# A change to a kernel

A Trainium2 kernel in Tile. Each change is traced through the code before it is run; then its result is given, and at the end why.

## The inputs

From the reference program:

~~~python
D_MODEL = 1024
BATCH = 1
SEQ = 256
DEPTH = 1
CHUNK = 64
HEAD_DIM = 64
N_BRANCH = 4
BRANCH_WIDTH = D_MODEL // N_BRANCH
CONV_WIDTH = 3
SC_WIDTH = BRANCH_WIDTH
SB_HEADS = BRANCH_WIDTH // HEAD_DIM
SB_WIDTH = SB_HEADS * HEAD_DIM
SB_BLOCK = 128
RW_HEADS = BRANCH_WIDTH // HEAD_DIM
RW_WIDTH = RW_HEADS * HEAD_DIM
RW_DECAY_LORA = 64
RW_A_LORA = 64
RW_GATE_LORA = 128
RW_GN_EPS = 64e-5
RW_DECAY_SCALE = math.exp(-0.5)
SG_GROUPS = 4
SG_WIDTH = BRANCH_WIDTH
SG_GROUP_WIDTH = SG_WIDTH // SG_GROUPS
SG_CHUNK = 128
D_FF = ((8 * D_MODEL // 3 + 127) // 128) * 128
RMS_EPS = 1e-6
LN_EPS = 1e-5
SC_OFF = 0
SB_OFF = SC_OFF + 3 * SC_WIDTH
RW_OFF = SB_OFF + 3 * SB_WIDTH
RW_COLS = 3 * RW_WIDTH + RW_DECAY_LORA + RW_A_LORA + RW_GATE_LORA
SG_OFF = RW_OFF + RW_COLS
GATE_OFF = SG_OFF + 2 * SG_WIDTH
IN_COLS = GATE_OFF + N_BRANCH * D_MODEL
DEPTH_2 = 2
N_A = DEPTH_2 // 2
N_B = DEPTH_2 - N_A
MIX_WIDTH = D_MODEL
MEM_LEN = 256
MEM_HEADS = 4
SWA_KV_HEADS = 4
EPS = 1e-6
def setup_inputs(seed=0):
    out = dict(first_inputs(seed))
    for name, value in second_inputs(seed + 1).items():
        if name != "x":
            out[name + "_2"] = value
    return out
def setup_inputs(seed=0):
    import zlib
    import numpy as np
    out = dict(_drawn_inputs(seed))
    spreads = {}
    factors = {'gate_b': 3.319,
     'rw_w2': 3.731,
     'rw_a0': 6.818,
     'rw_k_k': 8.0,
     'rw_k_a': 6.116,
     'rw_gn_g': 6.726,
     'rw_gn_b': 8.0,
     'sg_ln_g': 8.0,
     'sg_ln_b': 29.939,
     'sg_b': 5.686,
     'norm_mix_2': 4.231,
     'pool_scale_2': 4.195,
     'kv_norm_2': 8.0,
     'k_norm_2': 21.74,
     'q_norm_2': 22.258,
     'mem_norm_2': 8.0,
     'mem_q_norm_2': 8.0,
     'mem_k_norm_2': 8.0,
     'sinks_2': 64.0,
     'norm_mlp_2': 5.162}
    for name, (base, spread) in spreads.items():
        noise = np.random.default_rng([zlib.crc32(name.encode()), seed]).standard_normal(out[name].shape)
        drawn = base * np.exp(spread * noise) if base else spread * noise
        out[name] = jnp.asarray(drawn.astype(out[name].dtype))
    for name, factor in factors.items():
        out[name] = (out[name] * factor).astype(out[name].dtype)
    return out
~~~

## The kernel

This version passes the check below. Parts that the changes do not touch are left out, as marked.

~~~python
import math
from contextlib import ExitStack
import numpy as np
import concourse.bass as bass
from concourse import mybir
F32 = mybir.dt.float32
F32R = mybir.dt.float32r
I32 = mybir.dt.int32
AF = mybir.ActivationFunctionType
ALU = mybir.AluOpType
AX = mybir.AxisListType
P = 128
T = 256
D = 1024
KT = D // P
NFF = 2816 // P
NFF2 = 4096 // P
CH = 64
RMS_EPS = 1e-6
# ... lines 20 to 27 left out
SLOPES = [2.0 ** (-8.0 * (h + 1) / 12.0) for h in range(12)]
def _constants():
    s = np.arange(P)[:, None]
    t = np.arange(P)[None, :]
    same = (s // CH) == (t // CH)
# ... lines 33 to 46 left out
    swa = [(f"bias{h}", -SLOPES[h] * np.concatenate([prev, cur], 1)) for h in range(12)]
# ... lines 48 to 63 left out
    tt = np.arange(P)
# ... lines 65 to 71 left out
    offs, cols, at = {}, [], 0
# ... lines 73 to 77 left out
    return offs, np.ascontiguousarray(np.concatenate(cols, axis=1))
# ... lines 79 to 94 left out
def build(tc, I, out):
    nc = tc.nc
    stepping = [False]
    class Pinned:
        def __init__(self, engine):
            self.engine = engine
# ... lines 101 to 108 left out
    V, S, G, TE = nc.vector, nc.scalar, nc.gpsimd, Pinned(nc.tensor)
    ctx = ExitStack()
    def pool(name, psum=False):
# ... lines 112 to 115 left out
    def nm(base):
        uid[0] += 1
        return f"{base}_{uid[0]}"
    cp = ctx.enter_context(pool("cp"))
    wp = ctx.enter_context(pool("wp"))
    ap8 = ctx.enter_context(pool("ap8"))
    sp = ctx.enter_context(pool("sp"))
    ps = ctx.enter_context(pool("ps", psum=True))
    def psum_mm():
        return ps.tile([P, 512], F32, name=nm("mm"), tag="mm", bufs=3)
# ... lines 126 to 151 stand in the diff
        return tc.high_priority(offset=40)
    def ft(x, k):
        return x[k] if isinstance(x, list) else x[:, k]
    side = []
    def tick():
        stepping[0] = True
        for entry in list(side):
            entry[2] += entry[1]
            while entry[2] >= 1 and entry in side:
                entry[2] -= 1
                if next(entry[0], entry) is entry:
                    side.remove(entry)
        stepping[0] = False
    def beside(g, wait=0, rate=0.5):
        entry = [g, rate, 1 - rate * (1 + wait)]
        side.append(entry)
        return entry
    def finish(*entries):
        for entry in entries or list(side):
            if entry in side:
                side.remove(entry)
                for _ in entry[0]:
                    pass
# ... lines 175 to 208 stand in the diff
        return V.tensor_tensor(out=o, in0=a, in1=b, op=op)
    def ts(o, a, s1, s2=None, op0=ALU.mult, op1=None):
        if s2 is None:
            V.tensor_scalar(out=o, in0=a, scalar1=s1, scalar2=None, op0=op0)
        else:
            return V.tensor_scalar(out=o, in0=a, scalar1=s1, scalar2=s2, op0=op0, op1=op1)
    def squares(x, f="M", pin=False):
        acc = scr([P, T], "ssa", f)
        for k in range(KT):
            sq = acc if k == 0 else scr([P, T], "ssq", f)
            i = S.activation(out=sq, in_=ft(x, k), func=AF.Square)
            if k:
                tt(acc, acc, sq, ALU.add)
            elif pin:
                late(i)
        return acc
    def token_sums(o, acc):
        for j in range(2):
            TE.matmul(o[:, j : j + 1], acc[:, j * P : j * P + P], ones[:, 0:1], start=True, stop=True)
        return o
    def power(r, z=None):
        G.tensor_tensor(out=r, in0=r if z is None else z, in1=mhalf[:, : r.shape[-1]], op=ALU.pow)
    def mean_sq(sqs, f="M", dst=None):
# ... lines 232 to 248 stand in the diff
        o = psum(f) if o is None else o
        for j in range(2):
            TE.matmul(o[:, at + 2 * j : at + 2 * j + 2], sq[:, j * P : j * P + P], bones[:, 0:P:64],
# ... lines 252 to 278 left out
    def pvec(name, a=0, b=None):
        lo, hi = PV[name]
        return pv[:, lo + a : hi if b is None else lo + b]
# ... lines 282 to 286 left out
    o = psum_mm()[:, :T]
    for _ in range(7):
        TE.matmul(o, cold[:, :P], cold, start=True, stop=True)
    ph1 = ExitStack()
    m1 = ph1.enter_context(pool("m1"))
    def mt(shape, name, dt=F32, tag=None, bufs=1):
# ... lines 293 to 310 stand in the diff
        yield
        yield
        power(rtok, mean_sq(sqs, "B"))
        yield
        spread_sb(rtok, rs, "B")
    beside(input_norm(), 0, 1.0)
# ... lines 317 to 321 left out
    def shifted(b, o):
        zq[b] = q2("zl", "A")
        for j in range(2):
            n = 2 * b + j
            z = scr([P, T], "zr")
            with urgent():
                tt(z, o[j], rs)
# ... lines 329 to 335 stand in the diff
            wlo = q2("wlo", "A")
            nc.sync.dma_start(out=wlo, in_=I["lora"])
            CM = load_const(m1, "cm")
            CI = load_const(m1, "ci")
        shifted(b, o)
# ... lines 341 to 347 stand in the diff
        sgx = scr([P, T], "sgx", "A")
        S.activation(out=sgx, in_=xx[:, 1], func=AF.Sigmoid)
        th = scr([P, T], "th", "A")
        S.activation(out=th[0:64], in_=xx[0:64, 0], func=AF.Tanh)
        yield
        ow, oa, og_ = psum("A"), psum("A"), psum("A")
# ... lines 354 to 374 left out
        kkr, sq = q2("kkr", "A"), q2("sq", "A")
        for j in range(2):
            S.mul(kkr[:, j], k2_[:, j], pvec("rw_k_k", j, j + 1))
        S.activation(out=sq, in_=kkr, func=AF.Square)
# ... lines 379 to 389 left out
        S.activation(out=ex, in_=ex, func=AF.Exp, scale=-DECAY)
        S.activation(out=flat(epos), in_=flat(scum), func=AF.Exp, scale=DECAY)
        S.activation(out=eneg, in_=scum, func=AF.Exp, scale=-DECAY)
        S.activation(out=gfac[:, 0:7], in_=gfac[:, 0:7], func=AF.Exp, scale=-DECAY)
# ... lines 394 to 445 left out
        for m in LEVELS:
            nb = P // (2 * m)
# ... lines 448 to 538 left out
        gnb, sq = q2("gnb", "A"), q2("sq", "A")
# ... lines 540 to 543 left out
        V.tensor_reduce(out=mean8, in_=heads(yt), op=ALU.add, axis=AX.X)
        ts(mean8, mean8, 1.0 / 64)
        tt(heads(yt), heads(yt), per_head(mean8), ALU.subtract)
        S.activation(out=sq, in_=yt, func=AF.Square)
        V.tensor_reduce(out=var8, in_=heads(sq), op=ALU.add, axis=AX.X)
# ... lines 549 to 562 left out
        both = lambda z: z.rearrange("p (o n) -> p o n", o=1).to_broadcast([P, 2, 256])
        yield
        tt(yt, yt, both(gnb[:, 0]))
        tt(sq, sq, both(gnb[:, 1]), ALU.add)
        tt(yt, yt, sq, ALU.add)
        yield
        o = psum("A")
        for j in range(2):
            for a in range(2):
# ... lines 572 to 585 stand in the diff
                with urgent():
                    S.activation(out=g, in_=og[j], func=AF.Sigmoid, bias=pvec("gate_b", 8 * br + n, 8 * br + n + 1))
# ... lines 588 to 594 stand in the diff
                    (V if br == 2 else G).tensor_tensor(out=merged[:, n], in0=merged[:, n], in1=g, op=ALU.add)
            tick()
    def scaled_keys(dst, z, gain, f):
        sq = scr([P, T], "ssq", f)
        S.activation(out=sq, in_=z, func=AF.Square)
# ... lines 600 to 618 left out
    mkv = [(cp.tile([P, 2, T], F32, name=f"mk{l}"), cp.tile([P, 2, 256], F32, name=f"mv{l}")) for l in range(2)]
    mmem, rmem = cp.tile([P, 2], F32, name="mmem"), cp.tile([P, 2], F32, name="rmem")
    hm = []
    def memory():
# ... lines 623 to 625 left out
        mem_k = lambda k: memT[k // 2][:, k % 2]
        for _ in range(4):
            yield
        sqs = squares([mem_k(k) for k in range(KT)], "B")
        yield
        yield
        yield
        power(rmem, mean_sq(sqs, "B", mmem))
# ... lines 634 to 670 stand in the diff
    nc.sync.dma_start(out=wm, in_=I["sgw"])
# ... lines 672 to 687 stand in the diff
            V.bn_stats(out=bst, in_=vg[:, n])
            mv = scr([P, 2], "mv", "B")
            V.bn_aggr(out=mv, in_=bst)
            ts(mv[:, 1:2], mv[:, 1:2], LN_EPS, op0=ALU.add)
            power(mv[:, 1:2])
# ... lines 693 to 698 left out
        for n in range(2):
            yield
            o = psum("B")
            for g in range(4):
                TE.matmul(o[64 * (g % 2) : 64 * (g % 2) + 64, (g // 2) * P : (g // 2) * P + P],
                          vg[:, n, 64 * g : 64 * g + 64], wm[:, g], start=True, stop=True)
            nt = slice(n * P, n * P + P)
# ... lines 706 to 720 stand in the diff
    G.memset(zero, 0.0)
# ... lines 722 to 740 stand in the diff
    def sb_weights(o, nh, nk):
        beta, keep, incl = (q2(n, "B", shape=(P, 512)) for n in ("beta", "keep", "incl"))
        S.activation(out=beta, in_=o, func=AF.Sigmoid, scale=0.125)
        S.activation(out=keep, in_=o, func=AF.Sigmoid, scale=-0.125)
        b3, k3 = (z.rearrange("p (h k) -> p h k", h=nh)[:, :, nk - P :] for z in (beta, keep))
# ... lines 746 to 760 left out
    def stick_breaking():
        o = psum("B")
        for j in range(2):
            for h in range(2):
                TE.matmul(o[:, (2 * j + h) * P : (2 * j + h + 1) * P], qbd[j][:, h, :P], kT_[:, j, :P],
                          start=True, stop=True)
        w = sb_weights(o, 4, P)
# ... lines 768 to 781 stand in the diff
            for h in range(2):
                TE.matmul(o[:, h * T : h * T + T], qbd[j][:, h, P:], kT_[:, j], start=True, stop=True)
# ... lines 784 to 787 left out
            o = psum("B")[:, :P]
            for h in range(2):
                c = slice((2 * j + h) * 64, (2 * j + h) * 64 + 64)
# ... lines 791 to 797 stand in the diff
    gated_output("sc", 0, True)
    gated_output("sg", 3)
    finish(sb)
    finish(rw)
    beside(memory(), 0, 1 / 2)
    gated_output("sb", 1)
# ... lines 804 to 831 stand in the diff
    bp = phb.enter_context(pool("bp"))
# ... lines 833 to 840 stand in the diff
        S.mul(a, o, tap(2))
        stt(a[:, 1:], o[:, : T - 1], tap(1), a[:, 1:])
# ... lines 843 to 892 stand in the diff
    def q_heads(p, z, f, bufs=2):
        qb = p.tile([P, 2, T], F32, name=nm("qb"), tag="qb" + f, bufs=bufs)
        G.memset(qb, 0.0)
        sq = p.tile([P, T], F32, name=nm("qsq"), tag="qsq" + f, bufs=bufs)
        S.activation(out=sq, in_=z, func=AF.Square)
        for a in range(2):
# ... lines 899 to 905 stand in the diff
        yield
        two = lambda y: y.rearrange("p (o a) -> p o a", o=2)
        mxs = scr([P, 4], "mxs", f)
        sc = p.tile([P, 2, 512], F32, name=nm("sc"), tag="sc" + f)
        raw, nks = [], []
# ... lines 911 to 932 left out
        for tb in range(2):
            for a in range(2):
                i = 2 * tb + a
                S.activation(out=sc[:, tb, a * nks[tb] : (a + 1) * nks[tb]], in_=raw[tb][:, a], func=AF.Exp,
                             scale=1.0 if swa is not None else r[:, i : i + 1], bias=neg[:, i : i + 1],
                             accum_out=den[:, i : i + 1])
# ... lines 939 to 961 left out
        for tb, pT in enumerate(pTs):
            nsb = nks[tb] // P
            for a in range(2):
                for s in range(nsb):
                    i = a * nsb + s
                    TE.matmul(oav[:, (2 * tb + a) * 64 : (2 * tb + a) * 64 + 64], pT[:, i * P : i * P + P],
                              vt[:, s, vh[a] * 64 : vh[a] * 64 + 64], start=(s == 0), stop=(s == nsb - 1))
        ot = p.tile([P, 4, 64], F32, name=nm("ot"), tag="ot" + f)
        tt(ot, oav[:, :256].rearrange("p (i c) -> p i c", i=4),
           rc.rearrange("p (i o) -> p i o", o=1).to_broadcast([P, 4, 64]))
        yield
# ... lines 973 to 1047 stand in the diff
        G.tensor_copy(inv[:, W0:], CQ("invw")[:, n : n + 1].to_broadcast([P, T - W0]))
        G.tensor_copy(inv[:, :W0], CQ("invc")[:, n * W0 : n * W0 + W0])
        o = psum_mm()
        parts = [(ws[0], slice(0, P))] if ws[0] == ws[1] else [(ws[a], slice(64 * a, 64 * a + 64)) for a in range(2)]
        for i, (w, ch) in enumerate(parts):
            for tb in range(2):
                band = bands[:, WINDOWS.index(w), tb * T : tb * T + T]
                for z in (uh, ul):
                    TE.matmul(o[:, i * T : i * T + T], z[:, tb, n * P : n * P + P], band,
                              start=(tb == 0 and z is uh), stop=(tb == 1 and z is ul))
        dd = scr([P, T], "dd")
# ... lines 1059 to 1090 stand in the diff
                yield
    beside(tiles((5, 4, 3, 2)))
    main_block(1)
    main_block(0)
    pool_product(1)
    tick()
# ... lines 1097 to 1144 stand in the diff
    qs = queries(0)
    for nb in range(3):
        both(windowed(nb, qs), 0)
# ... lines 1148 to 1170 stand in the diff
        return np.concatenate([v, v]).reshape(P, 1)
    def pairs(a, axis):
        n = a.shape[axis]
        head = lambda h: a[:, 64 * h : 64 * h + 64] if axis else a[64 * h : 64 * h + 64]
        parts = [head(h) for pr in SWA_PAIRS for h in pr]
        parts.append(a[:, 768:] if axis else a[768:])
# ... lines 1177 to 1202 stand in the diff
    A["sgb"] = np.ascontiguousarray(
        np.repeat(i["sg_b"][0].reshape(2, 2, 1, P), 64, axis=2).reshape(2, P, P).transpose(1, 0, 2))
    A["lngb"] = np.ascontiguousarray(
        np.broadcast_to(np.stack([i["sg_ln_g"][0], i["sg_ln_b"][0]]), (P, 2, 256)))
# ... lines 1207 to 1224 left out
def kernel(**inputs):
    import concourse.bacc as bacc
    import concourse.tile as tile
    from concourse.bass_utils import run_bass_kernel_spmd
    arrays = _host_arrays(inputs)
    nc = bacc.Bacc("TRN2", target_bir_lowering=False, num_devices=1)
    I = {
# ... lines 1232 to 1240 stand in the diff
~~~

## The check

Each version is built for the chip and then run in the instruction-level simulator with its race detector on. The run must end, and the outputs must be finite and agree with the reference within bounds. A version can fail by a data race, a semaphore race, a deadlock, NaN or inf, wrong values, a read of memory that it has not written, or a refusal by the build. The simulator fills memory that was never written with NaN and refuses most reads of bytes that still belong to an earlier tile. Tile gives a tile its slot at its first write; tiles of one tag take their slots in the order in which the code first writes them, while other ready work may be reordered; a deadlock over slots is found when the kernel is built. The race detector takes semaphore waits and drains, with what follows from them, as order. Queue order serves between TensorE's matmuls and transposes, except in the row-tile case below; on another engine it does not order a compute instruction's write after an earlier compute instruction's read, whatever the distance. It also counts as data races, when nothing orders them, two engines on one PSUM bank and 32-partition quadrant, reads included; two matmuls from different row tiles of one tiling mode into one bank and quadrant; and two Pool instructions in which different Q7 cores both read or both write the same 16 partitions, the cores being counted from each operand's start partition. A wait on an engine's compute instruction covers its earlier compute instructions. Most reads of SBUF or PSUM bytes last written under another tensor's name are refused, padding included.

## Change 1, to the kernel above

~~~diff
--- before.py
+++ after.py
@@ -126,26 +126,38 @@
     def psum(f):
         tag, n = {"M": ("sa", 3), "A": ("sa", 3), "B": ("sb", 2)}[f]
         return ps.tile([P, 512], F32, name=nm("ps"), tag=tag, bufs=n)
-    def t8(dt=F32, p=None, tag="a8", bufs=4):
-        return (p or ap8).tile([P, KT, T], dt, name=nm(tag), tag=tag, bufs=bufs)
+    def t8():
+        return ap8.tile([P, KT, T], F32, name=nm("a8"), tag="a8", bufs=4)
+    def tok8():
+        return ap8.tile([P, 2, D], F32, name=nm("a8"), tag="a8", bufs=4)
+    class Pair:
+        def __init__(self, h, l):
+            self.h, self.l = h, l
+        def __getitem__(self, i):
+            return Pair(self.h[i], self.l[i])
+    def pair(make):
+        return Pair(make(), make())
+    def pair8(p=None, tag="a8", bufs=4):
+        return pair(lambda: (p or ap8).tile([P, KT, T], F32R, name=nm(tag), tag=tag, bufs=bufs))
     def scr(shape, name, f="M", bufs=None):
         small = shape[-1] < 64
         tag = name if bufs else ("t" if small else "s") + f
         n = bufs or (16 if small else {"M": 6, "A": 6, "B": 4}[f])
         return sp.tile(shape, F32, name=nm(name), tag=tag, bufs=n)
-    def load_split(src, kt, tag="w", bufs=4, size=4):
-        raw = wp.tile([P, size, 256], F32, name=nm("raw"), tag=tag + "raw", bufs=bufs)
-        nc.sync.dma_start(out=raw[:, :kt], in_=src)
-        wh = wp.tile([P, size, 256], F32R, name=nm("wh"), tag=tag + "h", bufs=bufs)
-        wl = wp.tile([P, size, 256], F32R, name=nm("wl"), tag=tag + "l", bufs=bufs)
+    def load_split(src, kt, n=256, tag="w", bufs=4, size=1024):
+        raw = wp.tile([P, size], F32, name=nm("raw"), tag=tag + "raw", bufs=bufs)
+        wh = wp.tile([P, size], F32R, name=nm("wh"), tag=tag + "h", bufs=bufs)
+        wl = wp.tile([P, size], F32R, name=nm("wl"), tag=tag + "l", bufs=bufs)
+        m = kt * n
+        nc.sync.dma_start(out=raw[:, :m].rearrange("p (k n) -> p k n", n=n), in_=src)
         with tc.high_priority(offset=hp[0]):
-            S.copy(wh[:, :kt], raw[:, :kt])
-            V.tensor_tensor(out=wl[:, :kt], in0=raw[:, :kt], in1=wh[:, :kt].bitcast(F32), op=ALU.subtract)
-        return wh, wl
-    def mm3(o, ah, al, bh, bl, first, last):
-        TE.matmul(o, ah, bh, start=first, stop=False)
-        TE.matmul(o, ah, bl, start=False, stop=False)
-        TE.matmul(o, al, bh, start=False, stop=last)
+            S.copy(wh[:, :m], raw[:, :m])
+            V.tensor_tensor(out=wl[:, :m], in0=raw[:, :m], in1=wh[:, :m].bitcast(F32), op=ALU.subtract)
+        return Pair(*(z[:, :m].rearrange("p (k n) -> p k n", n=n) for z in (wh, wl)))
+    def mm3(o, a, b, first, last):
+        TE.matmul(o, a.h, b.h, start=first, stop=False)
+        TE.matmul(o, a.h, b.l, start=False, stop=False)
+        TE.matmul(o, a.l, b.h, start=False, stop=last)
     def late(ins):
         tc.keep_in_program_order(ins)
     def urgent():
@@ -175,34 +187,55 @@
     def both(gs, wait=0):
         for i, g in enumerate(gs):
             beside(g, wait + i)
-    def fm_block(src, xh, xl, kt=KT, pre=None, bank=psum_mm):
+    def fm_block(src, x, kt=KT, pre=None, bank=psum_mm, first_half=None):
         o = [bank()[:, :T] for _ in range(2)]
         n = 2 if pre else 4
         for a in range(0, kt, n):
             b = min(a + n, kt)
-            wh, wl = pre[a // n] if pre else load_split(src[:, a:b], b - a)
+            w = pre[a // n] if pre else load_split(src[:, a:b], b - a)
+            if a and first_half:
+                finish(first_half)
             for j in range(2):
                 c = slice(j * P, j * P + P)
                 for k in range(a, b):
-                    mm3(o[j], wh[:, k - a, c], wl[:, k - a, c], ft(xh, k), ft(xl, k), k == 0, k == kt - 1)
+                    mm3(o[j], w[:, k - a, c], ft(x, k), k == 0, k == kt - 1)
                 tick()
         return o
-    def tm_block(src, xh, xl):
+    def tm_block(src, x):
         o = [psum_mm()[:, :T] for _ in range(2)]
         for a in range(0, KT, 4):
-            wh, wl = load_split(src[:, a : a + 4], 4)
+            w = load_split(src[:, a : a + 4], 4)
             for j in range(2):
                 c = slice(j * P, j * P + P)
                 for k in range(a, a + 4):
-                    mm3(o[j], ft(xh, k)[:, c], ft(xl, k)[:, c], wh[:, k - a], wl[:, k - a], k == 0, k == KT - 1)
+                    mm3(o[j], ft(x, k)[:, c], w[:, k - a], k == 0, k == KT - 1)
                 tick()
         return o
-    def split(h, l, src):
-        S.copy(h, src)
-        V.tensor_tensor(out=l, in0=src, in1=h.bitcast(F32), op=ALU.subtract)
-    def split_scaled(h, l, src, g):
-        S.mul(h, src, g)
-        V.scalar_tensor_tensor(out=l, in0=src, scalar=g, in1=h.bitcast(F32), op0=ALU.mult, op1=ALU.subtract)
+    def wide_block(src, x, kt):
+        o = [psum_mm() for _ in range(2)]
+        for a in range(0, kt, 2):
+            w = load_split(src[:, a : a + 2], 2, 512)
+            for j in range(2):
+                c = slice(j * P, j * P + P)
+                for k in range(a, a + 2):
+                    mm3(o[j], ft(x, k)[:, c], w[:, k - a], k == 0, k == kt - 1)
+                tick()
+        return o
+    def features(h, ks, use, f="M"):
+        for k0 in ks[::2]:
+            o = psum(f)
+            for i in range(4):
+                k, j = k0 + i // 2, i % 2
+                TE.transpose(o[:, i * P : i * P + P], h[:, j, k * P : k * P + P], ident)
+            for k in (k0, k0 + 1):
+                use(k, o[:, (k - k0) * T : (k - k0) * T + T])
+            yield
+    def split(x, src):
+        S.copy(x.h, src)
+        V.tensor_tensor(out=x.l, in0=src, in1=x.h.bitcast(F32), op=ALU.subtract)
+    def split_scaled(x, src, g):
+        S.mul(x.h, src, g)
+        V.scalar_tensor_tensor(out=x.l, in0=src, scalar=g, in1=x.h.bitcast(F32), op0=ALU.mult, op1=ALU.subtract)
     def stt(o, a, sc, b, op0=ALU.mult, op1=ALU.add):
         return V.scalar_tensor_tensor(out=o, in0=a, scalar=sc, in1=b, op0=op0, op1=op1)
     def tt(o, a, b, op=ALU.mult):
@@ -232,17 +265,24 @@
         r = scr([P, 2], "msq", f) if dst is None else dst
         ts(r, token_sums(psum(f)[:, 0:2], sqs), 1.0 / D, RMS_EPS, ALU.mult, ALU.add)
         return r
-    def rstd_tok(sqs, f="M"):
-        r = mean_sq(sqs, f)
-        power(r)
-        return r
+    class TokenSums:
+        def __init__(self, name):
+            self.ss = cp.tile([P, 2, 2], F32, name=nm("ss" + name), tag="ss", bufs=3)
+        def add(self, z, j, cb):
+            sq = scr([P, 512], "sqw", bufs=1)
+            S.activation(out=sq, in_=z, func=AF.Square, accum_out=self.ss[:, j, cb : cb + 1])
+        def mean(self, dst=None):
+            r = scr([P, 2], "msq") if dst is None else dst
+            tt(r, self.ss[:, :, 0], self.ss[:, :, 1], ALU.add)
+            ts(r, r, 1.0 / D, RMS_EPS, ALU.mult, ALU.add)
+            return r
     def spread(r, f="M"):
         o = psum(f)[:, :T]
         for j in range(2):
             TE.matmul(o[:, j * P : j * P + P], r[:, j : j + 1].to_broadcast([P, P]), ident, start=True, stop=True)
         return o
     def spread_sb(r, dst=None, f="M"):
-        s = scr([P, T], "rstd", bufs=3) if dst is None else dst
+        s = scr([P, T], "rstd", bufs=1) if dst is None else dst
         S.copy(s, spread(r, f))
         return s
     def head_sums(sq, f, o=None, at=0):
@@ -293,18 +333,18 @@
         return m1.tile(shape, dt, name=nm(name), tag=tag or name, bufs=bufs)
     def q2(name, f, dt=F32, shape=(P, 2, T)):
         return m1.tile(list(shape), dt, name=nm(name), tag="q" + f, bufs={"A": 16, "B": 10}[f])
-    xT, xh, xl = t8(), t8(F32R), t8(F32R)
+    xT, xp = t8(), pair8()
     first = []
     w_first = I["w_in"][9]
     for q in range(4):
         nc.sync.dma_start(out=xT[:, 2 * q : 2 * q + 2], in_=I["xT"][:, 2 * q : 2 * q + 2])
         for k in (2 * q, 2 * q + 1):
-            split_scaled(xh[:, k], xl[:, k], xT[:, k], pvec("mix_norm_g", k, k + 1))
+            split_scaled(xp[:, k], xT[:, k], pvec("mix_norm_g", k, k + 1))
         first.append(load_split(w_first[:, 2 * q : 2 * q + 2], 2))
-    z_first = fm_block(w_first, xh, xl, pre=first, bank=lambda: psum("M"))
+    z_first = fm_block(w_first, xp, pre=first, bank=lambda: psum("M"))
     CB = load_const(cp, "cb")
     ident, bones, ones = CB("ident"), CB("bones"), CB("ones")
-    rtok, rs = cp.tile([P, 2], F32, name="rtok"), scr([P, T], "rstd", bufs=3)
+    rtok, rs = cp.tile([P, 2], F32, name="rtok"), scr([P, T], "rstd", bufs=1)
     def input_norm():
         sqs = squares(xT, pin=True)
         yield
@@ -329,7 +369,7 @@
             S.mul(zq[b][:, j], z, omu[:, n : n + 1])
             stt(zq[b][:, j, 1:], z[:, : T - 1], pvec("rw_mu", n, n + 1), zq[b][:, j, 1:])
     for b in (1, 0, 2):
-        o = fm_block(I["w_in"][6 + b], xh, xl)
+        o = fm_block(I["w_in"][6 + b], xp)
         if b == 1:
             finish()
             shifted(3, z_first)
@@ -341,7 +381,7 @@
     r2, k2_, v2, xx = zq
     yh = {}
     def y_pair(name, f):
-        yh[name] = (q2("yh" + name, f, F32R), q2("yl" + name, f, F32R))
+        yh[name] = pair(lambda: q2("y" + name, f, F32R))
         return yh[name]
     def rwkv():
         sig, av, gv = q2("sig", "A"), q2("av", "A"), q2("gv", "A")
@@ -572,14 +612,13 @@
                 TE.transpose(o[:, j * T + a * P : j * T + a * P + P], yt[:, a, j * P : j * P + P], ident)
         tt(flat(gv), flat(gv), o)
         yield
-        h_, l_ = y_pair("rw", "A")
-        split(h_, l_, gv)
+        split(y_pair("rw", "A"), gv)
         yield
     def gated_output(name, br, first=False):
-        bh, bl = yh[name]
+        b = yh[name]
         for nb in range(4):
-            og = fm_block(I["w_in"][12 + 4 * br + nb], nh, nl)
-            wh, wl = load_split(I["outs"][br, nb], 2, tag="o", bufs=2, size=2)
+            og = fm_block(I["w_in"][12 + 4 * br + nb], np_)
+            w = load_split(I["outs"][br, nb], 2, tag="o", bufs=2, size=512)
             for j in range(2):
                 n = 2 * nb + j
                 g = scr([P, T], "gate", bufs=4)
@@ -588,7 +627,7 @@
                 o = (psum("A") if br in (1, 2) else psum_mm())[:, :T]
                 for k in range(2):
                     c = slice(j * P, j * P + P)
-                    mm3(o, wh[:, k, c], wl[:, k, c], bh[:, k], bl[:, k], k == 0, k == 1)
+                    mm3(o, w[:, k, c], b[:, k], k == 0, k == 1)
                 with urgent():
                     tt(merged[:, n] if first else g, o, g)
                 if not first:
@@ -634,37 +673,36 @@
         for l in range(2):
             if l == 0:
                 t = [mt([P, 4, T], "mem", F32R, "at", 4) for _ in range(4)]
-                hm.append([[t[2 * i + k // 4][:, k % 4] for k in range(KT)] for i in range(2)])
+                hm.append([Pair(*(t[2 * i + k // 4][:, k % 4] for i in range(2))) for k in range(KT)])
             else:
                 t = [q2("mem", "A", F32R) for _ in range(8)]
-                hm.append([[t[4 * i + k // 2][:, k % 2] for k in range(KT)] for i in range(2)])
+                hm.append([Pair(*(t[4 * i + k // 2][:, k % 2] for i in range(2))) for k in range(KT)])
             for k in range(KT):
-                split_scaled(hm[l][0][k], hm[l][1][k], mem_k(k), pvec("mem_norm_2", 8 * l + k, 8 * l + k + 1))
+                split_scaled(hm[l][k], mem_k(k), pvec("mem_norm_2", 8 * l + k, 8 * l + k + 1))
                 yield
     def memory_keys(l):
-        o = fm_block(I["w_mkv"][l, 0], *hm[l])
+        o = fm_block(I["w_mkv"][l, 0], hm[l])
         return [scaled_keys(mkv[l][0][:, j], o[j], mem_gain[:, l : l + 1], "B") for j in range(2)]
     def memory_keys_norm(l, sqs):
         return together(*(normed_keys(mkv[l][0][:, j], sqs[j], "B", mmem) for j in range(2)))
     def memory_values(l):
-        o = tm_block(I["w_mkv"][l, 1], *hm[l])
+        o = tm_block(I["w_mkv"][l, 1], hm[l])
         for j in range(2):
             S.mul(mkv[l][1][:, j], o[j], rmem[:, j : j + 1])
     rw = beside(rwkv(), 0, 1.2 / 2)
     bsb, csb, cx, ac = (q2(n, "B") for n in ("bsb", "csb", "cx", "ac"))
     for dst, blk in ((bsb, 0), (csb, 1), (cx, 2)):
-        o = fm_block(I["w_in"][blk], xh, xl)
+        o = fm_block(I["w_in"][blk], xp)
         with urgent():
             for j in range(2):
                 tt(dst[:, j], o[j], rs)
-    h_, l_ = y_pair("sc", "B")
     tt(cx, cx, csb)
     for j in range(2):
         S.mul(ac[:, j], cx[:, j], pvec("sc_conv_w", 4 + j, 5 + j))
         stt(ac[:, j, 1:], cx[:, j, : T - 1], pvec("sc_conv_w", 2 + j, 3 + j), ac[:, j, 1:])
         stt(ac[:, j, 2:], cx[:, j, : T - 2], pvec("sc_conv_w", j, j + 1), ac[:, j, 2:])
     tt(ac, ac, bsb)
-    split(h_, l_, ac)
+    split(y_pair("sc", "B"), ac)
     sgb = mt([P, 2, P], "sgb")
     nc.sync.dma_start(out=sgb, in_=I["sgb"])
     wm, lngb = q2("sgw", "B", shape=(P, 4, P)), q2("lngb", "B")
@@ -672,16 +710,16 @@
     nc.sync.dma_start(out=lngb, in_=I["lngb"])
     tt(wm, wm, over(CM("tril"), 4))
     ug, vg = q2("ug", "B"), q2("vg", "B")
-    o = fm_block(I["w_in"][10], xh, xl)
+    o = fm_block(I["w_in"][10], xp)
     with urgent():
         for j in range(2):
             tt(ug[:, j], o[j], rs)
     S.activation(out=ug, in_=ug, func=AF.Gelu_apprx_tanh)
-    o = tm_block(I["w_in"][11], xh, xl)
+    o = tm_block(I["w_in"][11], xp)
     for j in range(2):
         S.activation(out=vg[:, j], in_=o[j], func=AF.Gelu_apprx_tanh, scale=rtok[:, j : j + 1])
     def spatial():
-        h_, l_ = y_pair("sg", "B")
+        y = y_pair("sg", "B")
         mvs = []
         for n in range(2):
             bst = scr([P, 6], "bst", "B")
@@ -706,15 +744,15 @@
             mx = scr([P, 2, P], "mx", "B")
             tt(mx, o[:, :T].rearrange("p (j t) -> p j t", j=2), sgb, ALU.add)
             tt(mx, mx, ug[:, :, nt])
-            split(h_[:, :, nt], l_[:, :, nt], mx)
+            split(y[:, :, nt], mx)
     sg = beside(spatial(), 0, 1.0)
-    nh, nl = t8(F32R), t8(F32R)
+    np_ = pair8()
     def normalised():
         for k in range(KT):
             xn = scr([P, T], "xr")
             nc.sync.dma_start(out=xn, in_=I["xT"][:, k])
             late(stt(xn, xn, pvec("mix_norm_g", k, k + 1), rs, ALU.mult, ALU.mult))
-            split(nh[:, k], nl[:, k], xn)
+            split(np_[:, k], xn)
             yield
     norm = beside(normalised(), 0, 0.8)
     zero = mt([P, 1], "zero")
@@ -722,19 +760,19 @@
     qbd = [q2("qbd", "B") for _ in range(2)]
     for z in qbd:
         G.memset(z, 0.0)
-    o = fm_block(I["w_in"][3], xh, xl)
+    o = fm_block(I["w_in"][3], xp)
     with urgent():
         for j in range(2):
             tt(qbd[j][0:64, 0], o[j][0:64], rs[0:64])
             tt(qbd[j][64:128, 1], o[j][64:128], rs[64:128])
     finish(sg)
     kT_ = q2("kT", "B")
-    o = fm_block(I["w_in"][4], xh, xl)
+    o = fm_block(I["w_in"][4], xp)
     with urgent():
         for j in range(2):
             tt(kT_[:, j], o[j], rs)
     vtm = q2("vtm", "B")
-    o = tm_block(I["w_in"][5], xh, xl)
+    o = tm_block(I["w_in"][5], xp)
     with urgent():
         for j in range(2):
             S.mul(vtm[:, j], o[j], rtok[:, j : j + 1])
@@ -768,14 +806,14 @@
         yield
         wT0 = sb_transposed(w)
         yield
-        h_, l_ = y_pair("sb", "B")
+        y = y_pair("sb", "B")
         o = psum("B")
         for j in range(2):
             for h in range(2):
                 c = slice((2 * j + h) * 64, (2 * j + h) * 64 + 64)
                 TE.matmul(o[64 * h : 64 * h + 64, j * P : j * P + P], vtm[:, 0, c],
                           wT0[:, (2 * j + h) * P : (2 * j + h + 1) * P], start=True, stop=True)
-        split(h_[:, :, :P], l_[:, :, :P], o[:, :T].rearrange("p (j t) -> p j t", j=2))
+        split(y[:, :, :P], o[:, :T].rearrange("p (j t) -> p j t", j=2))
         for j in range(2):
             yield
             o = psum("B")
@@ -791,7 +829,7 @@
                 for s in range(2):
                     TE.matmul(o[64 * h : 64 * h + 64], vtm[:, s, c], wT1[:, (2 * h + s) * P : (2 * h + s + 1) * P],
                               start=(s == 0), stop=(s == 1))
-            split(h_[:, j, P:], l_[:, j, P:], o)
+            split(y[:, j, P:], o)
     sb = beside(stick_breaking())
     finish(norm)
     merged = t8()
@@ -804,28 +842,33 @@
     gated_output("rw", 2)
     finish()
     beside(memory_keys_norm(0, memory_keys(0)))
-    mh, ml = t8(F32R), t8(F32R)
+    mp = pair8()
     for n in range(KT):
-        split(mh[:, n], ml[:, n], merged[:, n])
-    x2 = t8()
-    for nb in range(4):
-        o = fm_block(I["w_o"][nb], mh, ml)
-        for j in range(2):
-            xr = scr([P, T], "xr")
-            nc.sync.dma_start(out=xr, in_=I["xT"][:, 2 * nb + j])
-            tt(x2[:, 2 * nb + j], o[j], xr, ALU.add)
-    sqs = squares(x2)
+        split(mp[:, n], merged[:, n])
+    x2 = tok8()
+    nc.sync.dma_start(out=x2, in_=I["xtok"])
+    sums = TokenSums("x2")
+    for cb in range(2):
+        o = wide_block(I["w_o"][cb], mp, KT)
+        for j in range(2):
+            z = x2[:, j, 512 * cb : 512 * cb + 512]
+            with urgent():
+                tt(z, o[j], z, ALU.add)
+            sums.add(z, j, cb)
     memory_values(0)
-    r = rstd_tok(sqs)
+    r = sums.mean()
+    power(r)
     ksq = memory_keys(1)
-    rs = spread_sb(r)
     finish()
-    xh, xl = t8(F32R), t8(F32R)
-    for k in range(KT):
-        xn = scr([P, T], "xn")
-        stt(xn, x2[:, k], pvec("ffn_norm_g", k, k + 1), rs, ALU.mult, ALU.mult)
-        split(xh[:, k], xl[:, k], xn)
+    xn = tok8()
+    for j in range(2):
+        late(S.mul(xn[:, j], x2[:, j], r[:, j : j + 1]))
+    xp = pair8()
+    def normalised_features():
+        yield from features(xn, range(KT), lambda k, z: split_scaled(xp[:, k], z, pvec("ffn_norm_g", k, k + 1)))
+    nf = beside(normalised_features(), 0, 1.0)
     memory_values(1)
+    finish(nf)
     beside(memory_keys_norm(1, ksq))
     ph1.close()
     phb = ExitStack()
@@ -833,8 +876,7 @@
     bands = bp.tile([P, 4, 2 * T], F32R, name="bands")
     ph2 = ExitStack()
     fp = ph2.enter_context(pool("fp"))
-    fh = fp.tile([P, NFF, T], F32R, name="fh")
-    fl = fp.tile([P, NFF, T], F32R, name="fl")
+    ff = pair(lambda: fp.tile([P, NFF, T], F32R, name=nm("ff")))
     def conv3(o, n):
         a = scr([P, T], "cv", "A")
         tap = lambda i: pvec("ffn_conv_w", 44 * i + n, 44 * i + n + 1)
@@ -843,50 +885,44 @@
         stt(a[:, 2:], o[:, : T - 2], tap(0), a[:, 2:])
         return a
     for n in range(NFF):
-        o = fm_block(I["w_up"][n], xh, xl)
+        o = fm_block(I["w_up"][n], xp)
         ga, va = conv3(o[0], n), conv3(o[1], NFF + n)
         S.activation(out=ga, in_=ga, func=AF.Silu)
         tt(va, va, ga)
-        split(fh[:, n], fl[:, n], va)
+        split(ff[:, n], va)
         if n in (4, 8):
             i = n // 4 - 1
             raw = bp.tile([P, 4, 256], F32, name=nm("raw"), tag="raw")
             nc.sync.dma_start(out=raw, in_=I["bands"][:, i])
             for a in range(2):
                 S.copy(bands[:, 2 * i + a], flat(raw[:, 2 * a : 2 * a + 2]))
-    x3 = t8()
-    for nb in range(4):
-        o = fm_block(I["w_dn"][nb], fh, fl, NFF)
-        for j in range(2):
-            n = 2 * nb + j
-            tt(x3[:, n], o[j], x2[:, n], ALU.add)
-    ph2.close()
     gf = pvec("final_norm_g")
     gm = cp.tile([P, KT], F32, name="gm")
     tt(gm, gf, pvec("norm_mix_2", 0, 8))
-    gh, gl = t8(F32R), t8(F32R)
-    for k in range(KT):
-        split_scaled(gh[:, k], gl[:, k], x3[:, k], gm[:, k : k + 1])
-    g2 = cp.tile([P, KT], F32, name="g2")
-    tt(g2, gf, gf)
-    accs = [scr([P, T], n, "A") for n in ("acc1", "acc2")]
-    for k in range(KT):
-        sq = scr([P, T], "ssq")
-        S.activation(out=sq, in_=x3[:, k], func=AF.Square)
-        if k == 0:
-            V.tensor_copy(accs[0], sq)
-            ts(accs[1], sq, g2[:, 0:1])
-        else:
-            tt(accs[0], accs[0], sq, ALU.add)
-            stt(accs[1], sq, g2[:, k : k + 1], accs[1])
+    gp = pair8()
+    x3, y3 = tok8(), x2
+    gfb = fp.tile([P, D], F32, name="gfb")
+    nc.sync.dma_start(out=gfb, in_=I["gfb"])
+    sums3, sumsy = TokenSums("x3"), TokenSums("y3")
+    gm_split = lambda k, z: split_scaled(gp[:, k], z, gm[:, k : k + 1])
+    for cb in range(2):
+        o = wide_block(I["w_dn"][cb], ff, NFF)
+        c = slice(512 * cb, 512 * cb + 512)
+        for j in range(2):
+            with urgent():
+                tt(x3[:, j, c], o[j], x2[:, j, c], ALU.add)
+        tf = beside(features(x3, range(4 * cb, 4 * cb + 4), gm_split), 1, 1.0)
+        for j in range(2):
+            sums3.add(x3[:, j, c], j, cb)
+            G.tensor_tensor(out=y3[:, j, c], in0=x3[:, j, c], in1=gfb[:, c], op=ALU.mult)
+            sumsy.add(y3[:, j, c], j, cb)
+    ph2.close()
     def final_norms():
         r1, r2, m2 = (cp.tile([P, 2], F32, name=n) for n in ("r1", "r2", "m2"))
-        o = psum("M")
-        for a in range(2):
-            token_sums(o[:, 2 * a : 2 * a + 2], accs[a])
-        ts(r1, o[:, 0:2], 1.0 / D, RMS_EPS, ALU.mult, ALU.add)
+        sums3.mean(r1)
         ts(r2, r1, RMS_EPS)
-        stt(m2, o[:, 2:4], 1.0 / D, r2)
+        tt(m2, sumsy.ss[:, :, 0], sumsy.ss[:, :, 1], ALU.add)
+        stt(m2, m2, 1.0 / D, r2)
         power(r1)
         power(r2, m2)
         return r1, r2, m2
@@ -899,7 +935,7 @@
             hs = slice(64 * a, 64 * a + 64)
             S.copy(qb[hs, a], z[hs])
         return qb, sq
-    def attend(p, f, dst_h, dst_l, q, m, kT, vt, vh, swa=None):
+    def attend(p, f, dst, q, m, kT, vt, vh, swa=None):
         qb, sq = q
         r = scr([P, 4], "rq", f)
         head_factor(r, head_sums(sq, f)[:, 0:4], m, f)
@@ -973,75 +1009,68 @@
         o = psum(f)[:, :T]
         for tb in range(2):
             TE.transpose(o[:, tb * P : tb * P + P], flat(ot[:, 2 * tb : 2 * tb + 2]), ident)
-        split(dst_h, dst_l, o)
-    def mem_attention(p, l, qs, m, yh_, yl_):
-        return [attend(p, "AB"[j], yh_[:, 6 + j], yl_[:, 6 + j], qs[j], m, mkv[l][0][:, j], mkv[l][1],
-                       (2 * j, 2 * j + 1)) for j in range(2)]
-    def mlp(h, l):
+        split(dst, o)
+    def mem_attention(p, l, qs, m, y):
+        return [attend(p, "AB"[j], y[:, 6 + j], qs[j], m, mkv[l][0][:, j], mkv[l][1], (2 * j, 2 * j + 1)) for j in range(2)]
+    def mlp(h, hp_, sums, l, use, tf):
         ph = ExitStack()
         p = ph.enter_context(pool(nm("mlp")))
-        gh, gl = t8(F32R), t8(F32R)
-        for k in range(KT):
-            split_scaled(gh[:, k], gl[:, k], h[:, k], pvec("norm_mlp_2", 8 * l + k, 8 * l + k + 1))
-        uh = p.tile([P, NFF2, T], F32R, name=nm("uh"), tag="uh")
-        ul = p.tile([P, NFF2, T], F32R, name=nm("ul"), tag="ul")
-        rs2 = p.tile([P, T], F32, name=nm("rs2"), tag="rs2")
-        def scale():
-            yield
-            yield
-            sqs = squares(h)
-            yield
-            yield
-            rt = mean_sq(sqs)
-            V.reciprocal(rt, rt)
-            yield
-            yield
-            spread_sb(rt, rs2)
-        beside(scale())
+        u = pair(lambda: p.tile([P, NFF2, T], F32R, name=nm("u")))
+        rs2 = p.tile([P, 2], F32, name=nm("rs2"), tag="rs2")
+        V.reciprocal(rs2, sums.mean())
         for nb in range(NFF2 // 2):
-            o = fm_block(I["w_up2"][l, nb], gh, gl)
+            o = fm_block(I["w_up2"][l, nb], hp_, first_half=None if nb else tf)
             for j in range(2):
                 n = 2 * nb + j
                 r = scr([P, T], "rl", "A")
                 S.activation(out=r, in_=o[j], func=AF.Relu)
                 sq = scr([P, T], "rq", "A")
                 tt(sq, r, r)
-                split(uh[:, n], ul[:, n], sq)
-        hn = t8()
-        for nb in range(4):
-            o = fm_block(I["w_dn2"][l, nb], uh, ul, NFF2)
+                split(u[:, n], sq)
+        hn = tok8()
+        tf = None
+        for cb in range(2):
+            o = wide_block(I["w_dn2"][l, cb], u, NFF2)
+            c = slice(512 * cb, 512 * cb + 512)
             for j in range(2):
-                n = 2 * nb + j
-                t = scr([P, T], "gtmp")
-                tt(t, o[j], rs2)
-                tt(hn[:, n], h[:, n], t, ALU.add)
+                with urgent():
+                    stt(hn[:, j, c], o[j], rs2[:, j : j + 1], h[:, j, c])
+            tf = use(hn, cb)
         ph.close()
-        return hn
-    def out_half(l, a, yh_, yl_, h, hn, nbs=range(4)):
-        for nb in nbs:
-            wh, wl = load_split(I["w_out2"][l, nb, :, a : a + 4], 4)
+        return hn, tf
+    def out_half(l, a, y, h, hn, done=None):
+        tf = None
+        for cb in range(2):
+            o = wide_block(I["w_out2"][l, cb, :, a : a + 4], [y[:, a + k] for k in range(4)], 4)
+            c = slice(512 * cb, 512 * cb + 512)
             for j in range(2):
-                n = 2 * nb + j
-                o = psum_mm()[:, :T]
-                for k in range(4):
-                    c = slice(j * P, j * P + P)
-                    mm3(o, wh[:, k, c], wl[:, k, c], yh_[:, a + k], yl_[:, a + k], k == 0, k == 3)
-                tick()
-                tt(hn[:, n], o, h(n), ALU.add)
+                with urgent():
+                    tt(hn[:, j, c], o[j], h(j, c), ALU.add)
+            if done:
+                tf = done(hn, cb)
+        return tf
+    def to_mlp(l):
+        sums, g = TokenSums("h"), pair8()
+        use = lambda k, z: split_scaled(g[:, k], z, pvec("norm_mlp_2", 8 * l + k, 8 * l + k + 1))
+        def done(hn, cb):
+            tf = beside(features(hn, range(4 * cb, 4 * cb + 4), use), 1, 1.0)
+            for j in range(2):
+                sums.add(hn[:, j, 512 * cb : 512 * cb + 512], j, cb)
+            return tf
+        return g, sums, done
     hp[0] = 10
     ph3 = ExitStack()
     pp = ph3.enter_context(pool("pp"))
     CQ = load_const(pp, "cq")
-    yh_, yl_ = t8(F32R, pp, "yh", 1), t8(F32R, pp, "yl", 1)
+    y = pair8(pp, "y", 2)
     uh, ul = (pp.tile([P, 2, 768], F32R, name=n) for n in ("uh", "ul"))
-    dh, dl = (pp.tile([P, 6, T], F32R, name=n) for n in ("dh", "dl"))
-    o = fm_block(I["w_in2"][0, 3], gh, gl)
+    dp = pair(lambda: pp.tile([P, 6, T], F32R, name=nm("dp")))
+    o = fm_block(I["w_in2"][0, 3], gp, first_half=tf)
     qs = [q_heads(pp, o[j], "AB"[j], 1) for j in range(2)]
     W0 = WINDOWS[-1]
-    mains = tm_block(I["w_in2"][0, 2], gh, gl)
+    mains = tm_block(I["w_in2"][0, 2], gp)
     r1, r2, m2 = final_norms()
-    s1 = pp.tile([P, T], F32, name="s1")
-    att = mem_attention(pp, 0, qs, m2, yh_, yl_)
+    att = mem_attention(pp, 0, qs, m2, y)
     def pool_tile(n):
         ws = [WINDOWS[(n * P + 64 * a) // 192] for a in range(2)]
         inv = pp.tile([P, T], F32, name=nm("inv"), tag="inv", bufs=2)
@@ -1059,32 +1088,30 @@
         for i, (w, ch) in enumerate(parts):
             z = o[ch, i * T : i * T + T]
             tt(dd[ch], z, inv[ch])
-        split(dh[:, n], dl[:, n], dd)
+        split(dp[:, n], dd)
     def main_block(nb, o=None):
-        o = o or tm_block(I["w_in2"][0, nb], gh, gl)
+        o = o or tm_block(I["w_in2"][0, nb], gp)
         for tb in range(2):
             cs, rc = slice(256 * nb, 256 * nb + 256), r2[:, tb : tb + 1]
             S.mul(uh[:, tb, cs], o[tb], rc)
             stt(ul[:, tb, cs], o[tb], rc, uh[:, tb, cs].bitcast(F32), ALU.mult, ALU.subtract)
     def pool_product(g):
-        wh, wl = (z.rearrange("p a (b c) -> p (a b) c", c=P) for z in load_split(I["pool"][g], 4))
+        w = load_split(I["pool"][g], 8, P)
         for n in range(3):
             ks = [i for i, (k, m) in enumerate(POOL_BLOCKS) if m == n]
             o = psum_mm()[:, :T]
             for i in ks:
                 k = 3 * g + POOL_BLOCKS[i][0]
-                mm3(o, wh[:, i], wl[:, i], dh[:, k], dl[:, k], i == ks[0], i == ks[-1])
+                mm3(o, w[:, i], dp[:, k], i == ks[0], i == ks[-1])
             m = 3 * g + n
-            split_scaled(yh_[:, m], yl_[:, m], o, pvec("pool_scale_2", m, m + 1))
-    def residual(n):
-        h0 = scr([P, T], "h0")
-        stt(h0, x3[:, n], gf[:, n : n + 1], s1, ALU.mult, ALU.mult)
-        return h0
+            split_scaled(y[:, m], o, pvec("pool_scale_2", m, m + 1))
+    def residual(j, c):
+        S.mul(y3[:, j, c], y3[:, j, c], r1[:, j : j + 1])
+        return y3[:, j, c]
     main_block(2, mains)
     both(att, 1)
     def tiles(ns):
         yield
-        spread_sb(r1, s1)
         for n in ns:
             pool_tile(n)
             if n % 2 == 0:
@@ -1097,48 +1124,53 @@
     pool_tile(1)
     pool_tile(0)
     finish()
-    h1 = t8()
-    out_half(0, 4, yh_, yl_, residual, h1, (0, 1))
+    h1 = tok8()
+    out_half(0, 4, y, residual, h1)
     pool_product(0)
-    out_half(0, 4, yh_, yl_, residual, h1, (2, 3))
-    out_half(0, 0, yh_, yl_, lambda n: h1[:, n], h1)
+    g, sums, done = to_mlp(0)
+    tf = out_half(0, 0, y, lambda j, c: h1[:, j, c], h1, done)
     ph3.close()
     phb.close()
-    h2 = mlp(h1, 0)
+    kvp = []
+    sums2 = TokenSums("h2")
+    kv_split = lambda k, z: split_scaled(kvp[0][:, k], z, pvec("kv_norm_2", k, k + 1))
+    def after_mlp(hn, cb):
+        kvp.extend([] if kvp else [pair8()])
+        tf = beside(features(hn, range(4 * cb, 4 * cb + 4), kv_split), 1, 1.0)
+        for j in range(2):
+            sums2.add(hn[:, j, 512 * cb : 512 * cb + 512], j, cb)
+        return tf
+    h2, tf = mlp(h1, g, sums, 0, after_mlp, tf)
     ph4 = ExitStack()
     wa = ph4.enter_context(pool("wa"))
     CS = load_const(wa, "cs")
     snk = wa.tile([P, 12], F32, name="snk")
     nc.gpsimd.dma_start(out=snk, in_=I["sinks"])
-    ah, al = t8(F32R), t8(F32R)
-    for k in range(KT):
-        split_scaled(ah[:, k], al[:, k], h2[:, k], pvec("kv_norm_2", k, k + 1))
-    sqs = squares(h2)
+    bq = pair8(wa, "bq", 2)
     kn = wa.tile([P, 2, T], F32, name="kn")
-    o = fm_block(I["w_kv"][0], ah, al)
+    o = fm_block(I["w_kv"][0], kvp[0], first_half=tf)
     ksq = [scaled_keys(kn[:, j], o[j], swa_gain, "B") for j in range(2)]
     mtok, rtok = wa.tile([P, 2], F32, name="mtok"), wa.tile([P, 2], F32, name="rtok")
     def kv_norm():
-        power(rtok, mean_sq(sqs, dst=mtok))
+        power(rtok, sums2.mean(mtok))
         yield
     beside(kv_norm(), 1)
-    o = tm_block(I["w_kv"][1], ah, al)
+    qf = beside(features(h2, range(KT), lambda k, z: split_scaled(bq[:, k], z, pvec("norm_mix_2", 8 + k, 9 + k)), "B"))
+    o = tm_block(I["w_kv"][1], kvp[0])
     vt = wa.tile([P, 2, 256], F32, name="vt")
     for j in range(2):
         S.mul(vt[:, j], o[j], rtok[:, j : j + 1])
     beside(together(*(normed_keys(kn[:, j], ksq[j], "B", mtok) for j in range(2))))
-    bh, bl = t8(F32R, wa, "bh", 1), t8(F32R, wa, "bl", 1)
-    for k in range(KT):
-        split_scaled(bh[:, k], bl[:, k], h2[:, k], pvec("norm_mix_2", 8 + k, 9 + k))
-    yh_, yl_ = t8(F32R, wa, "yh", 1), t8(F32R, wa, "yl", 1)
+    finish(qf)
+    y = pair8(wa, "y", 2)
     def queries(nb):
-        o = fm_block(I["w_in2"][1, nb], bh, bl)
+        o = fm_block(I["w_in2"][1, nb], bq)
         return [q_heads(wa, o[j], "AB"[j]) for j in range(2)]
     def windowed(nb, qs):
         def one(j):
             n = 2 * nb + j
             heads = SWA_PAIRS[n]
-            return attend(wa, "AB"[j], yh_[:, n], yl_[:, n], qs[j], mtok, kn[:, n // 3], vt,
+            return attend(wa, "AB"[j], y[:, n], qs[j], mtok, kn[:, n // 3], vt,
                           (heads[0] // 3, heads[1] // 3),
                           {"bias": [CS(f"bias{h}") for h in heads], "sinks": snk[:, 2 * n : 2 * n + 2]})
         return [one(0), one(1)]
@@ -1148,23 +1180,26 @@
         qs = queries(nb + 1)
     tick()
     tick()
-    both(mem_attention(wa, 1, qs, mtok, yh_, yl_), 0)
-    h3 = t8()
-    out_half(1, 0, yh_, yl_, lambda n: h2[:, n], h3)
+    both(mem_attention(wa, 1, qs, mtok, y), 0)
+    h3 = tok8()
+    out_half(1, 0, y, lambda j, c: h2[:, j, c], h3)
     finish()
-    out_half(1, 4, yh_, yl_, lambda n: h3[:, n], h3)
+    g, sums, done = to_mlp(1)
+    tf = out_half(1, 4, y, lambda j, c: h3[:, j, c], h3, done)
     ph4.close()
-    h4 = mlp(h3, 1)
-    for n in range(KT):
-        (nc.sync, nc.scalar)[n % 2].dma_start(out=out[:, n], in_=h4[:, n])
+    def store(hn, cb):
+        for j in range(2):
+            c = slice(512 * cb, 512 * cb + 512)
+            (nc.sync, nc.scalar)[j].dma_start(out=out[:, j, c], in_=hn[:, j, c])
+    mlp(h3, g, sums, 1, store, tf)
     ctx.close()
 def _host_arrays(i):
     i = {k: np.ascontiguousarray(v) for k, v in i.items()}
     def fm(a):
         return np.ascontiguousarray(a.T.reshape(-1, P, a.shape[0]).transpose(1, 0, 2))
-    def blocks(w):
+    def blocks(w, c=256):
         k, n = w.shape
-        return np.ascontiguousarray(w.reshape(k // P, P, n // 256, 256).transpose(2, 1, 0, 3))
+        return np.ascontiguousarray(w.reshape(k // P, P, n // c, c).transpose(2, 1, 0, 3))
     def cols(v):
         return v.reshape(-1, P).T
     def twice(v):
@@ -1177,26 +1212,28 @@
         return np.concatenate(parts, axis=axis)
     A = {}
     A["xT"] = fm(i["x"][0])
+    A["xtok"] = np.ascontiguousarray(i["x"][0].reshape(2, P, D).transpose(1, 0, 2))
+    A["gfb"] = np.ascontiguousarray(np.broadcast_to(i["final_norm_g"], (P, D)))
     A["memT"] = fm(i["mem_2"][0])
     A["w_in"] = blocks(i["w_in"][0])
     A["outs"] = np.stack([blocks(i[n][0]) for n in ("sc_out", "sb_out", "rw_out", "sg_out")])
-    A["w_o"] = blocks(i["w_o"][0])
+    A["w_o"] = blocks(i["w_o"][0], 512)
     w = i["w_up"][0].reshape(D, 2, NFF, P).transpose(0, 2, 1, 3).reshape(D, 2 * NFF * P)
     A["w_up"] = blocks(w)
-    A["w_dn"] = blocks(i["w_down"][0])
+    A["w_dn"] = blocks(i["w_down"][0], 512)
     A["w_in2"] = np.stack([blocks(i["w_in_2"][0]), blocks(pairs(i["w_in_2"][1], 1))])
-    A["w_out2"] = np.stack([blocks(i["w_out_2"][0]), blocks(pairs(i["w_out_2"][1], 0))])
+    A["w_out2"] = np.stack([blocks(i["w_out_2"][0], 512), blocks(pairs(i["w_out_2"][1], 0), 512)])
     A["w_mkv"] = np.stack([blocks(i["w_mem_kv_2"][l]) for l in range(2)])
     A["w_kv"] = blocks(i["w_kv_2"])
     A["w_up2"] = np.stack([blocks(i["w_up_2"][l]) for l in range(2)])
-    A["w_dn2"] = np.stack([blocks(i["w_down_2"][l]) for l in range(2)])
+    A["w_dn2"] = np.stack([blocks(i["w_down_2"][l], 512) for l in range(2)])
     pool = np.zeros((2, 384, 384), dtype=np.float32)
     for g in range(4):
         a = 192 * (g % 2)
         pool[g // 2, a : a + 192, a : a + 192] = i["pool_w_2"][0, g]
     pool = pool.reshape(2, 3, P, 3, P)
     pool = [pool[:, k, :, n] for k, n in POOL_BLOCKS] + [np.zeros((2, P, P), dtype=np.float32)]
-    A["pool"] = np.ascontiguousarray(np.stack(pool, axis=2).reshape(2, P, 4, 256))
+    A["pool"] = np.ascontiguousarray(np.stack(pool, axis=2).reshape(2, P, 8, P))
     A["lora"] = np.ascontiguousarray(
         np.stack([np.concatenate([i["rw_w2"][0], i["rw_a2"][0]], axis=0), i["rw_g2"][0]], axis=1))
     A["sgw"] = np.ascontiguousarray(i["sg_w"][0].transpose(2, 0, 1))
@@ -1232,9 +1269,9 @@
         name: nc.dram_tensor("in_" + name, a.shape, mybir.dt.from_np(a.dtype), kind="ExternalInput").ap()
         for name, a in arrays.items()
     }
-    out = nc.dram_tensor("out_h", (P, KT, T), F32, kind="ExternalOutput").ap()
+    out = nc.dram_tensor("out_h", (P, 2, D), F32, kind="ExternalOutput").ap()
     with tile.TileContext(nc) as tc:
         build(tc, I, out)
     r = run_bass_kernel_spmd(nc, [{"in_" + n: a for n, a in arrays.items()}], core_ids=[0])
     o = r.results[0]["out_h"]
-    return np.ascontiguousarray(o.transpose(1, 0, 2).reshape(D, T).T).reshape(1, T, D)
+    return np.ascontiguousarray(o.transpose(1, 0, 2).reshape(1, T, D))
~~~

### Trace

1. Diff in order.
 - `tok8` gives [P,2,D] tiles, 8 KiB, in tag `a8` (4 slots) beside `t8` and `pair8`.
 - `Pair` bundles h/l. `load_split` becomes flat, 1024 columns.
 - `wide_block` (two full `mm` banks) and `features` (transposes into one `sa`/`sb` bank) are new.
 - `TokenSums` adds tags `ss` (3) and `sqw` (1). `rstd` goes from 3 slots to 1.
 - Branch code and memory code take Pairs.
 - x2, x3, y3, h1, h2, h3 and the output become token-major. `gfb` and `xtok` are new inputs.
 - w_o, w_dn, w_out2 and w_dn2 are blocked by 512, and the pool weights by 128.

2. Weight shapes. `blocks(w, 512)` gives [2,P,kt,512]. `load_split(src[:, a : a + 2], 2, 512)` has m = 1024 and views the tile as [P,2,512], so it is full. For the pool weights, `load_split(I["pool"][g], 8, P)` has m = 1024; the host stack on axis 2 is 7 blocks plus a zero block, [2,P,8,P]. `outs` has kt = 2, n = 256, m = 512 and `size=512`. All agree.

3. `wide_block` by hand for w_dn, kt = 22. The a values are 0, 2, …, 20; the last trip has k = 20, 21 and stops at k == 21. The stationary operand is [P, 128 tokens] and the moving one [P,512]. The output is 512 fp32, one 2 KiB bank, which is the Trainium skill's limit for one matmul. Each `o[j]` has its own bank, so the two open groups do not clear each other's bits. `out_half` passes a list of Pairs, and `ft` indexes a list by k. Legal.

4. `features`. For k0 = 0 the four transposes fill columns 0, 128, 256, 384 with (k0,j0), (k0,j1), (k0+1,j0), (k0+1,j1). `use` reads 256 columns per k, which is feature-major over tokens. Could ScalarE reading k0+1 collide with VectorE still reading k0 in that bank? The skill calls two readers on one bank and quadrant a collision. Tile orders same-bank pairs of two engines within a tensor, and both reads are of one tile `o`. That orders them.

5. `a8` slots, in first-write order.
 - xT, xp.h, xp.l take three. np_.h takes the fourth and np_.l takes xT's slot, since xT's last reader is `squares`.
 - merged takes one xp slot and mp.h the other. mp.l and x2 take the np_ slots after the last gated output. xn takes merged's.
 - The new xp pair takes mp's, whose last readers are the w_o matmuls.
 - x3 takes xn's.

6. `gp = pair8()` is called before x3's `tok8()`. Does gp take a slot too early? Slots go at first write. x3's first write is the `tt` after the first `wide_block`; gp's is in `features` behind it. gp takes xp's slots, whose last readers are the w_up matmuls. Live then: x2/y3, x3, gp.h, gp.l, four in all.

7. Continuing, h1 takes x3's slot after the second `features` finishes. g takes gp's after `main_block(0)`. h2 takes y3's, whose last read is in `out_half(0, 4, …)`. kvp takes g's after the w_up2 matmuls. h3 takes h1's, the next g takes kvp's, and the final hn takes h2's after `out_half(1, 0, …)`. Every release depends only on earlier work; no cycle appears.

8. Is a feature consumed before it is written? `beside(…, 1, 1.0)` starts the entry at -1. `out_half` with kt = 4 gives 4 ticks in cb = 1: the counter reaches 0, then step k0 = 0, then k0 = 2, then the end. So g[0..3] exist before the mlp's a = 0 matmuls. The cb = 1 entry steps once at that block's second tick, and `if a and first_half: finish(first_half)` emits the rest before the a = 4 matmuls. For gp and kvp the second `wide_block` gives 22 and 32 ticks. For xp, `finish(nf)` precedes w_up; for bq, `finish(qf)` precedes the queries.

9. `side` holds other entries in some of these calls. In the two `out_half` calls with `done`, `finish()` has emptied it. In `out_half(1, 0, …)` attention runs beside, but `wide_block` holds two of three `mm` slots, as `fm_block` does.

10. TokenSums. `accum_out` fills ss[:, j, cb] for all four (j, cb) before any `mean`: x2 in its loop, x3/y3 before `final_norms`, h in `done`, h2 in `after_mlp`. Each is read before a third successor needs its slot. `mean` passes ALU.add explicitly, so the default multiply of `tt` does not apply. `sqw` is only written, never read.

11. y3 aliases x2. `tt(x3[:, j, c], o[j], x2[:, j, c])` is written before the Pool multiply into the same slice, and cb = 1 uses other columns. That is a tracked write-after-read. The Pool operands are SBUF, all from partition 0; `gfb` is DMAed whole beforehand. `residual` scales y3 by r1 once per (j, c), after the squares are summed.

12. Arithmetic. r1 is mean x3² + eps, and m2 = Σy3²/D + eps·r1 is formed before r1 is powered; with y3 = x3·gf this is the removed `g2` sum. In the mlp, rs2 = 1/(mean + eps) is now a per-token [P,1] scalar in `stt`, with one PSUM input. Output [P,2,D] transposed by (1,0,2) gives token j·128 + p, matching `xtok`.

13. `rstd` with one slot: the printed `spread_sb` calls that remain name a destination, and the calls that took a second slot are gone. Space: `sqw` adds 2 KiB and `rstd` gives back 2 KiB; `gfb` adds 4 KiB to fp, where ff is 44 KiB, while the mlp's u alone is 64 KiB. Untagged `nm("ff")`, `nm("u")` and `nm("dp")` tiles have distinct names, like the r1, r2, m2 tiles made in a generator.

14. Late binding: `xp`, `y`, `g` and `tf` are rebound, but the pending generators that use the old ones are drained by `finish()` first, or hold them as arguments or locals.

15. Weighing: no fault is found. The riskiest access is the mlp's first-block read of g, half of which is still being transposed; `finish(first_half)` and the four ticks close it. Some risk remains in the left-out lines. The forecast is a pass.

Verdict before the run: it passes the check (chance of passing: 84 in 100).

### Result

The version passed the check. It also gave the right result on a Trainium2 chip.

## Why change 1 passed

A near version deadlocked:

~~~text
DeadlockException: Deadlock detected!
Tile mm_1455_8593 (needed by I-8612, InstMatmult from kernel.py::104) is waiting for a slot of tag 'mm' of pool 'ps' (bufs=3); all of that tag's slots are held by mm_1442_8496, mm_1443_8497, mm_1454_8592.
Tile a8_1384_8160 (needed by I-8193, InstTensorScalarPtr from kernel.py::238) is waiting for a slot of tag 'a8' of pool 'ap8' (bufs=4); all of that tag's slots are held by a8_1330_7864, a8_1381_8157, a8_1382_8158, a8_1383_8159.
Tile wh_1467_8665 (needed by I-8668, InstTensorCopy from kernel.py::154) is waiting for a slot of tag 'wh' of pool 'wp' (bufs=4); all of that tag's slots are held by wh_1445_8499, wh_1449_8542, wh_1457_8595, wh_1460_8628.
[cut]
~~~

From that version to this one:

~~~diff
--- before.py
+++ after.py
@@ -1132,12 +1132,10 @@
     ph3.close()
     phb.close()
-    kvq = []
+    kvp = []
     sums2 = TokenSums("h2")
-    def both_norms(k, z):
-        split_scaled(kvq[0][:, k], z, pvec("kv_norm_2", k, k + 1))
-        split_scaled(kvq[1][:, k], z, pvec("norm_mix_2", 8 + k, 9 + k))
+    kv_split = lambda k, z: split_scaled(kvp[0][:, k], z, pvec("kv_norm_2", k, k + 1))
     def after_mlp(hn, cb):
-        kvq.extend([] if kvq else [pair8(), pair8()])
-        tf = beside(features(hn, range(4 * cb, 4 * cb + 4), both_norms), 1, 1.0)
+        kvp.extend([] if kvp else [pair8()])
+        tf = beside(features(hn, range(4 * cb, 4 * cb + 4), kv_split), 1, 1.0)
         for j in range(2):
             sums2.add(hn[:, j, 512 * cb : 512 * cb + 512], j, cb)
@@ -1149,6 +1147,7 @@
     snk = wa.tile([P, 12], F32, name="snk")
     nc.gpsimd.dma_start(out=snk, in_=I["sinks"])
+    bq = pair8(wa, "bq", 2)
     kn = wa.tile([P, 2, T], F32, name="kn")
-    o = fm_block(I["w_kv"][0], kvq[0], first_half=tf)
+    o = fm_block(I["w_kv"][0], kvp[0], first_half=tf)
     ksq = [scaled_keys(kn[:, j], o[j], swa_gain, "B") for j in range(2)]
     mtok, rtok = wa.tile([P, 2], F32, name="mtok"), wa.tile([P, 2], F32, name="rtok")
@@ -1157,12 +1156,14 @@
         yield
     beside(kv_norm(), 1)
-    o = tm_block(I["w_kv"][1], kvq[0])
+    qf = beside(features(h2, range(KT), lambda k, z: split_scaled(bq[:, k], z, pvec("norm_mix_2", 8 + k, 9 + k)), "B"))
+    o = tm_block(I["w_kv"][1], kvp[0])
     vt = wa.tile([P, 2, 256], F32, name="vt")
     for j in range(2):
         S.mul(vt[:, j], o[j], rtok[:, j : j + 1])
     beside(together(*(normed_keys(kn[:, j], ksq[j], "B", mtok) for j in range(2))))
+    finish(qf)
     y = pair8(wa, "y", 2)
     def queries(nb):
-        o = fm_block(I["w_in2"][1, nb], kvq[1])
+        o = fm_block(I["w_in2"][1, nb], bq)
         return [q_heads(wa, o[j], "AB"[j]) for j in range(2)]
     def windowed(nb, qs):
~~~

The tightest place is tag `a8` in pool `ap8`, `bufs=4`, while the first `mlp` writes `hn`. Needed together there are `h1` (read by `stt(hn[:, j, c], o[j], rs2[:, j : j + 1], h[:, j, c])` until the second column block), `hn`, and whatever `after_mlp` fills from the first half of `hn`. In the passing version that is `pair8()` once: h1, hn, kvp.h, kvp.l, exactly four.

The near version had `[pair8(), pair8()]`: six tiles for four slots. `both_norms`, stepped by the ticks of column block 1, needed slots for the second pair while `h1` was still to be read by that block, `hn` by that block and later code, and the first pair by the later `fm_block(I["w_kv"][0], …)`. The message shows it: an `a8` tile needed by an InstTensorScalarPtr waits with all four slots held. The numbers identify it as the second pair's `l`: a8_1381 to a8_1384 are four names in a row, which among the `a8` tiles only `[pair8(), pair8()]` makes, and line 238 is the `V.scalar_tensor_tensor` of `split_scaled`. The remaining holder, a8_1330, fits `hn`: the 50 names between are the two banks and 16 times three weight tiles of one `wide_block`. So `h1` had already given up its slot at the stall, and `hn` with two pairs still made five tiles for four slots. The waits on `mm` and `wh` fit work queued behind it.

The lines that prevent it are `kvp.extend([] if kvp else [pair8()])` and `bq = pair8(wa, "bq", 2)`, which puts the second split in pool `wa` under its own tag and fills it after `mlp`. The rule, four slots for tag `a8`, is in the code; the exhaustion is in the message.

The trace in hindsight. Steps 5 to 7 decided it: they follow the `a8` slots and find no cycle. Step 7 gives the right order, "kvp takes g's after the w_up2 matmuls", but does not count the four live tiles h1, hn, kvp.h, kvp.l, where no slot is spare. Its "h2 takes y3's, whose last read is in `out_half(0, 4, …)`" holds: `residual` is used there alone. Step 15 names the read of g as riskiest; the near version shows the slot count was. Step 14's "the pending generators that use the old ones are drained by `finish()` first, or hold them as arguments or locals" holds on the printed lines. Step 13 rests partly on left-out lines for `rstd`. The pass settles the doubt about those and the space.

To carry over. When a change lets a consumer begin on the first half of a block's output, count the tiles of the shared tag that are live before the second half is written, both members of each pair included, against `bufs`.
